# A change to a kernel

A Trainium2 kernel in raw Bass. Each change is traced through the code before it is run; then its result is given, and at the end why.

## The inputs

From the reference program:

~~~python
D_MODEL = 1024
BATCH = 1
SEQ = 512
DEPTH = 2
CHUNK = 64
Q_BLOCK = 128
ROPE_THETA = 10000.0
EPS = 1e-6
NEG_INF = -1e30
A_HEADS = 8
A_KV_HEADS = 2
A_HEAD_DIM = 64
A_WINDOW = 128
A_WIN_CHUNKS = A_WINDOW // CHUNK
MLA_HEADS = 8
MLA_Q_RANK = 256
MLA_KV_RANK = 128
MLA_NOPE = 64
MLA_ROPE = 32
MLA_V = 64
FOX_HEADS = 8
FOX_HEAD_DIM = 64
N_BRANCH = 3
BRANCH_WIDTH = 512
P_HEADS = 8
P_NKEYS = 128
P_EXPERTS = P_NKEYS * P_NKEYS
P_DKEY = 128
P_HALF = P_DKEY // 2
P_TOPK = 16
P_TOKEN_BLOCK = 128
IN_SIZES = (A_HEADS * A_HEAD_DIM, A_KV_HEADS * A_HEAD_DIM, A_KV_HEADS * A_HEAD_DIM,
            MLA_Q_RANK, MLA_KV_RANK, MLA_ROPE,
            FOX_HEADS * FOX_HEAD_DIM, FOX_HEADS * FOX_HEAD_DIM, FOX_HEADS * FOX_HEAD_DIM, FOX_HEADS,
            N_BRANCH * D_MODEL)
IN_COLS = sum(IN_SIZES)
kernel_name = "hybrid_chunk_causal_swa_mla_fox_peer"
~~~

The reference program's inputs, by name, type and shape:

~~~text
x: float32 [1, 512, 1024]
c: float32 [1, 1024]
w_ada: float32 [2, 1024, 6144]
b_ada: float32 [2, 6144]
norm1_g: float32 [2, 1024]
norm2_g: float32 [2, 1024]
w_in: float32 [2, 1024, 5800]
b_gate: float32 [2, 3072]
b_forget: float32 [2, 8]
swa_sink: float32 [2, 8]
swa_qnorm: float32 [2, 64]
swa_knorm: float32 [2, 64]
mla_q_norm: float32 [2, 256]
mla_w_q_up: float32 [2, 256, 768]
mla_kv_norm: float32 [2, 128]
mla_w_kv_up: float32 [2, 128, 1024]
mla_qnorm: float32 [2, 96]
mla_knorm: float32 [2, 96]
fox_qnorm: float32 [2, 64]
fox_knorm: float32 [2, 64]
w_branch: float32 [2, 3, 512, 1024]
w_out: float32 [2, 1024, 1024]
peer_w_q: float32 [2, 1024, 1024]
peer_sub_keys: float32 [2, 2, 128, 64]
peer_u: float32 [2, 16384, 1024]
peer_v: float32 [2, 16384, 1024]
~~~

## The kernel

This version passes the check below. Parts that the changes do not touch are left out, as marked.

~~~python
from contextlib import ExitStack
import numpy as np
import concourse.bass as bass
from concourse import mybir
F32 = mybir.dt.float32
F32R = mybir.dt.float32r
BF16 = mybir.dt.bfloat16
U32 = mybir.dt.uint32
ALU = mybir.AluOpType
ACT = mybir.ActivationFunctionType
AX = mybir.AxisListType
ds = bass.ds
LAYERS = 2
D = 1024
T = 512
KT = D // 128
TT = T // 128
# ... lines 18 to 25 left out
TOKENS = 32
SPARSE = 128
DENSE = T - SPARSE
# ... lines 29 to 33 left out
COLUMNS = {"query": 6, "select": 12, "route": 24, "rest": 8}
# ... lines 35 to 93 left out
    def __init__(self, sem, per_step, credit=8):
        self.sem = sem
# ... lines 96 to 102 left out
    def at(self, stage, layer, step, n):
        return layer * self.per_layer + step * self.per_step.get(stage, 0) + (self.base[stage] + n)
# ... lines 105 to 107 left out
    def begin(self, stage, layer, step, start=0):
# ... lines 109 to 120 left out
    def end(self, without=0):
# ... lines 122 to 125 left out
VECTOR_LINKS = {"ada": 1, "norm1": 1, "swa_kv": 4, "swa": 27, "mla_c": 6, "mla": 12, "fox": 8, "gates": 4, "norm2": 1,
                "query": 82, "select": 51}
PREPARE_LINKS = {"swa": 2, "mla": 4, "fox": 0}
SCALAR_LINKS = {"norm1": 1, "mla_c": 2, "norm2": 1}
def build_trunk(nc, x_t, stream, vecs, consts, c_t, gate_tiles, z_dram, tab_u, tab_v, u_rows, v_rows, out_t, route_dram, act_dram, layers=LAYERS):
    stages = PHASES
    ctx = ExitStack()
    with ctx:
        def sb(name, shape, dt=F32):
            return ctx.enter_context(nc.sbuf_tensor(name, shape, dt))
        def sem(name):
            return ctx.enter_context(nc.semaphore(name))
        signals = []
        def signal(name, per_step, credit=8):
            signals.append(Signal(sem(name), per_step, credit))
            return signals[-1]
        C = sb("C", [128, CONST_COLS])
        V = sb("V", [128, VEC_COLS])
        ident16 = sb("ident16", [128, 128], BF16)
        masks16 = sb("masks16", [128, 512], BF16)
        xT = sb("xT", [128, KT, T])
        W = sb("W", [128, SLOTS, 1024])
        modT = sb("modT", [128, 6 * KT])
        gain = sb("gain", [128, 2 * KT])
        spare = sb("spare", [128, 4, 16])
        gq = sb("gq", [128, 3])
        ident_r = sb("ident_r", [128, 128], F32R)
# ... lines 153 to 155 left out
        arena = mixer_memory.enter_context(nc.sbuf_tensor("arena", [128, ARENA], F32))
        gate_raw = mixer_memory.enter_context(nc.sbuf_tensor("gate_raw", [128, STEP_GATES, 1024], F32))
        z_in = gate_raw[:].rearrange("p a n -> p (a n)").rearrange("p (g t) -> p g t", t=T)
        at = [0]
# ... lines 160 to 177 left out
        v_cur = carve(T, [TT, 128])
# ... lines 179 to 197 left out
        shared = 2 * 4 * 1024 + 2 * DENSE
        at[0] = shared
        q_peer = carve(2 * T, [2, T])
        sval_cur = carve(2 * TT * 2 * 16, [2, TT, 2, 16])
        sidx_cur = carve(2 * TT * 2 * 16, [2, TT, 2, 16], U32)
        rest = carve(8 * 128, [8, 128])
        sval = carve(TT * HEADS * 32, [TT, HEADS, 2, 16])
        sidx = carve(TT * HEADS * 32, [TT, HEADS, 2, 16])
# ... lines 206 to 212 left out
        at[0] = shared
        route = [carve(128 * TOKENS, [128, TOKENS]) for _ in range(2)]
        cand = carve(HEADS * 256, [HEADS, 256])
        onehot16 = carve(HEADS * 256, [HEADS * 16, 16])
        pickT = carve(3 * DENSE, [3, DENSE])
        oh_i = cand.rearrange("p h (b i) -> p (h b) i", i=128).rearrange("p (b t) i -> p b t i", t=4)
        oh_g = onehot16.rearrange("p n c -> p (n c)").rearrange("p (b t i) -> p b t i", b=4, t=4)
# ... lines 220 to 224 left out
        assert at[0] <= ARENA, at[0]
        mixer_memory.close()
        h_lo = sb("h_lo", [128, KT, T], F32R)
        h_parts = [sb("h_hi", [128, KT, T], F32R), h_lo]
        u_parts = [sb("u_hi", [128, 4, 1024], F32R), sb("u_lo", [128, 4, 1024], F32R)]
        act_out = sb("act_out", [128, 2, DENSE])
        a_parts = [sb("a_hi", [128, 4, DENSE], F32R), sb("a_lo", [128, 4, DENSE], F32R)]
        act_in = sb("act_in", [128, 2, 4, DENSE])
        g_cur = sb("g_cur", [128, 2, DENSE // TOKENS, 4 * TOKENS])
# ... lines 234 to 239 stand in the diff
        PS += [ctx.enter_context(nc.psum_tensor(f"bank{i}", [128, 512], F32)) for i in (6, 7)]
        P0, S0, T0, O0, NS = PS[0:2], PS[2:4], PS[4:6], PS[6], PS[7]
        def cst(name):
            a, w = CONST[name]
            return C[:, a:a + w]
        def vec(name):
            a, w = VEC[name]
            return V[:, a:a + w]
# ... lines 248 to 258 left out
        held = sem("held")
# ... lines 260 to 296 left out
        per_column = {n: len(TILES[n][1]) for n in COLUMNS}
# ... lines 298 to 303 left out
        act_stored = [Signal(sem(f"act_stored{b}"), {n: 8 * w for n, w in COLUMNS.items()}, credit=16) for b in range(2)]
        key_scores = signal("key_scores", {"query": 2})
        key_scores_read = signal("key_scores_read", {"query": 2})
        pick_shifted = signal("pick_shifted", {"select": 1})
        pick_exp = signal("pick_exp", {"select": 1})
        picks_ready = signal("picks_ready", {"select": 3})
        picks_turned = signal("picks_turned", {"picked": 1})
        picks_copied = signal("picks_copied", {"picked": 1})
        Q = DENSE // 2 // 4
        QUADS = {}
        first = 0
        for n in range(COLUMNS["route"]):
            width = 0 if n >= 22 else 3 if n % 5 == 4 else 2
# ... lines 317 to 323 stand in the diff
        route_copied = signal("route_copied", {"route": Q})
        route_stored = [Signal(sem(f"route_stored{b}"), {"route": 48}, credit=16) for b in range(2)]
        h_hi_done = sem("h_hi_done")
        h_lo_done = sem("h_lo_done")
        act_loaded = [signal(f"act_loaded{b}", {"down": 16}, credit=0) for b in range(2)]
        g_loaded = [signal(f"g_loaded{b}", {"down": 16}, credit=0) for b in range(2)]
        weighted = signal("weighted", {"down": DOWN})
        a_hi_done = signal("a_hi_done", {"down": DOWN})
        a_lo_done = signal("a_lo_done", {"down": DOWN})
# ... lines 333 to 345 left out
        vector_chain = signal("vector_chain", VECTOR_LINKS)
# ... lines 347 to 349 left out
        def enter(eng, stage, layer):
            eng.wait_ge(boundary, (layer * nstage + stages.index(stage)) * 4 + 1)
# ... lines 352 to 372 left out
        def norms(stage):
            if stage == "swa_kv":
                return [([0], 128, 64, [vec("swa_k")], [k_cur[:, 0, :]], cst("block64"), "a")]
            if stage == "swa":
                return [([0], 128, 64, [gq[:, 0:1]], [q_next["swa"][:, 0, :]], cst("block64"), "a")]
            if stage == "mla_c":
                return [([0, 1], 128, 256, [vec("cq")[:, 0:1], vec("cq")[:, 1:2]],
                         [c_lat[:, 0, :], c_lat[:, 1, :]], cst("ones"), None),
                        ([2], 128, 128, [vec("ckv")], [c_lat[:, 2, :]], cst("ones"), None)]
            if stage == "mla":
                return [([2 * e + k], 96, 96, [(gq[:, 1:2], vec("mla_k"))[k]],
                         [(q_next, k_next)[k]["mla"][:, e, :]], cst("ones"), "b")
                        for e in range(2) for k in range(2)]
            return [([k], 128, 64, [(gq[:, 2:3], vec("fox_k"))[k]], [(q_next, k_next)[k]["fox"][:, 0, :]],
                     cst("block64"), None) for k in range(2)]
# ... lines 388 to 395 left out
        def column(stage, step, n):
            return step * COLUMNS[stage] + (FIRST_COLUMN[stage] + n - (QUERY_TILES if stage == "query" else 0))
# ... lines 398 to 409 left out
        def _(sp):
# ... lines 411 to 415 left out
            with sp.Fori(0, layers) as layer:
# ... lines 417 to 420 left out
                for stage in [s for s in STAGES if s in TILES and s not in EXPERT_STAGES]:
# ... lines 422 to 432 left out
                    with sp.Fori(0, steps) as step:
                        for n, slot in enumerate(slots):
                            if stage == "gates" and n < 2:
                                sp.wait_ge(gate_open.sem, gate_open.at("gates", layer, step, 3 * n + 3 - 6))
                                sp.dma_start(z_in[:, 3 * n:3 * n + 3, :].rearrange("p g t -> p (g t)"),
                                             z_dram[:, ds(step * (6 * T) + n * (3 * T), 3 * T)]).then_inc(z_loaded[n].sem, 16)
# ... lines 439 to 446 left out
                sp.wait_ge(tile_used.sem, layer * tile_used.per_layer + (max(tenant.values()) + 1))
                sp.sem_inc(held, 1)
                for stage in COLUMNS:
# ... lines 450 to 458 left out
                def load_down(step, first=False):
                    for n, slot in enumerate(TILES["down"][1]):
                        h = n // 4
                        if n % 4 == 0:
                            sp.wait_ge(a_lo_done.sem, a_lo_done.at("down", layer, step, n + 4 - DOWN))
                            sp.dma_start(act_in[:, h].rearrange("p n t -> p (n t)"),
                                         act_dram[:, ds(step * (DOWN * DENSE) + n * DENSE, 4 * DENSE)]
                                         ).then_inc(act_loaded[h].sem, 16)
                            sp.dma_start(g_cur[:, h], route_dram[:, :, ds(step * (DOWN * TOKENS) + n * TOKENS, 4 * TOKENS)]
                                         ).then_inc(g_loaded[h].sem, 16)
                        if first and n < 4:
                            sp.wait_ge(col_lo.sem, col_lo.at("rest", layer, 0, COLUMNS["rest"] + n + 1 - 4))
# ... lines 471 to 473 left out
                for b in range(2):
                    sp.wait_ge(route_stored[b].sem, route_stored[b].at("route", layer, STEPS["route"] - 1, 48))
# ... lines 476 to 489 left out
        def _(pe):
# ... lines 491 to 536 left out
            def values(stage, layer, step, n, w, act, off, pitch, kts, src=0):
                bank = proj_bank(stage, layer, step, n)
                for t in range(TT):
                    for k in range(kts):
                        last = mm(bank[:, t * 128:(t + 1) * 128], act[:, src + k, t * 128:(t + 1) * 128],
                                  w[:, k * pitch + off:k * pitch + off + 128], start=(k == 0), stop=(k == kts - 1))
                last.then_inc(tile_used.sem, 1)
# ... lines 544 to 621 left out
            def prepare(stage, layer, step, source=None):
# ... lines 623 to 636 left out
                if stage == "mla":
                    w = tile("mla", layer, step, 0)[0]
                    def up(n):
# ... lines 640 to 646 left out
                        else:
                            mm(bank[0:64, :], w[:, 384 + 64 * e:448 + 64 * e], c_lat[:, 2, :], start=True, stop=True)
                            mm(bank[64:96, :], cst("ident")[64:96, 64:96], k_rot[64:96, :],
                               start=True, stop=True, skip_group_check=True).then_inc(proj_ready.sem, 1)
                    return [(0, do(up, 0)), (1, do(up, 1)), (2, sums_of(0)), (2, sums_of(1)),
                            (3, rotate(0)), (3, rotate(1)), (4, do(up, 2)), (4, do(up, 3)),
                            (5, sums_of(2)), (5, sums_of(3)), (6, rotate(2)), (6, rotate(3)),
                            (7, do(values, "mla", layer, step, 4, w, c_lat, 512, 0, 1, src=2))]
                def up(n):
# ... lines 656 to 658 left out
                    else:
                        values("fox", layer, step, 2, w, hT, 0, 128, KT)
# ... lines 661 to 671 left out
            with pe.Fori(0, layers) as layer:
# ... lines 673 to 680 left out
                if "swa_kv" in stages:
# ... lines 682 to 685 left out
                    values("swa_kv", layer, 0, 1, w, hT, 0, 128, KT)
# ... lines 687 to 707 left out
                if "gates" in stages:
                    enter(pe, "gates", layer)
                    with pe.Fori(0, 4) as step:
                        for g in range(6):
# ... lines 712 to 715 left out
                            last = project(PS[2 + g % 2][:], wb[:, (g % 2) * 512:(g % 2) * 512 + 512], oT[i], kts=4)
                            last.then_inc((branch_ready if g % 2 == 0 else tile_used).sem, 1)
                    leave(pe)
                if "w_out" in stages:
                    enter(pe, "w_out", layer)
                    with pe.Fori(0, 2) as step:
                        for n in range(4):
                            w = load_wait("w_out", layer, step, n)
                            pe.wait_ge(mixed.sem, earlier(mixed, "w_out", layer, step, n, 4))
                            project(PS[n][:], w, mixT).then_inc(tile_used.sem, 1)
# ... lines 726 to 728 left out
                if "experts" in stages:
                    enter(pe, "experts", layer)
                    def product(stage, step, n, first=False, quad=None):
# ... lines 732 to 734 left out
                        if quad is not None and QUADS[n]:
                            beside = dict(zip((3, 7) if len(QUADS[n]) == 2 else (2, 5, 7), [[q] for q in QUADS[n]]))
                        t0, width = (0, T) if is_query(stage, n) else (SPARSE, DENSE)
                        for k in range(KT):
# ... lines 739 to 741 left out
                            last = product3(PS[6 + n % 2][:, 0:width],
# ... lines 743 to 748 left out
                    def score_keys(step, e):
                        pe.wait_ge(col_read.sem, col_read.at("query", layer, step, e + 1))
                        pe.wait_ge(key_scores_read.sem, key_scores_read.at("query", layer, step, e - 1))
                        for c in range(2):
                            for t in range(TT):
                                last = mm(PS[2 + 2 * e + c][:, t * 128:(t + 1) * 128],
# ... lines 755 to 757 left out
                    def turn_picks(step):
                        pe.wait_ge(picks_ready.sem, picks_ready.at("select", layer, step, 3))
                        pe.wait_ge(picks_copied.sem, picks_copied.at("picked", layer, step - 1, 0))
                        for n in range(3):
                            last = nc.tensor.transpose(PS[2][:, n * 128:(n + 1) * 128], pick[:, n, :], cst("ident"))
# ... lines 763 to 771 left out
                    def select(step, former=None):
                        for n in range(12):
                            product("select", step, n)
# ... lines 775 to 782 left out
                                          start=(p == 0), stop=(p == 1))
                        last.then_inc(h_turned, 1)
                    for n in range(12):
                        product("select", 0, n)
                        if n == 5:
                            turn_h()
                    select(1)
                    with pe.Fori(2, TT) as step:
                        select(step, step - 1)
# ... lines 792 to 797 stand in the diff
                                      start=True, stop=True)
                        last.then_inc(route_product.sem, 1)
                    turn_picks(TT - 1)
                    with pe.Fori(0, STEPS["route"]) as step:
                        for n in range(COLUMNS["route"]):
                            product("route", step, n, quad=quad)
                    for n in range(COLUMNS["rest"]):
                        product("rest", 0, n)
                    def outputs(step, first=False, last_step=False):
                        for j in range(DOWN):
# ... lines 808 to 810 left out
                            for i, bank in enumerate(DENSE_BANKS):
                                t0, d0 = i // 2 * 128, i % 2 * 512
                                if opens and i == 0:
                                    pe.wait_ge(route_copied.sem, route_copied.at("route", layer, STEPS["route"] - 1, Q))
# ... lines 815 to 818 left out
                                last = product3(PS[bank][:], [a[:, j % 4, t0:t0 + 128] for a in a_parts],
# ... lines 820 to 829 left out
                    for k in range(KT):
                        last = nc.tensor.transpose(pair[:, k * 128:(k + 1) * 128],
                                                   gathered_rows[:, 0, k * 128:(k + 1) * 128], cst("ident"))
                    last.then_inc(sparse_turned, 1)
                    for i, bank in enumerate(DENSE_BANKS):
                        pe.wait_ge(y_copied, layer * 6 + (i + 1))
                        pe.sem_inc(held, 1)
                        for c in range(4):
                            d0 = i % 2 * 512 + c * 128
                            last = nc.tensor.transpose(PS[bank][:, c * 128:(c + 1) * 128],
                                                       gathered_rows[:, 1 + i // 2, d0:d0 + 128], cst("ident"))
# ... lines 841 to 843 left out
        def _(act):
            chain = Chain(act, scalar_chain)
            fn = nc.scalar.activation
            def stream_norm(stage, layer):
                enter(act, stage, layer)
                chain.begin(stage, layer, 0)
                for k in range(KT):
                    if k >= 2:
                        act.wait_ge(square_sums.sem, square_sums.at(stage, layer, 0, k - 1))
                    fn(sq[:, k % 2, :], xT[:, k, :], ACT.Square).then_inc(squares.sem, 1)
                act.wait_ge(square_sums.sem, square_sums.at(stage, layer, 0, KT))
                chain.link(fn(lnv[:, 0, :], NS[:], ACT.Ln, bias=cst("eps"), scale=1.0 / D))
                fn(rstd[:, 0, :], lnv[:, 0, :], ACT.Exp, scale=-0.5).then_inc(stream_rstd.sem, 1)
                b = 0 if stage == "norm1" else 3 * KT
                for k in range(KT):
                    act.wait_ge(stream_scaled.sem, stream_scaled.at(stage, layer, 0, k + 1))
                    fn(hT[:, k, :], hT[:, k, :], ACT.Identity, bias=modT[:, b + k:b + k + 1])
                chain.end()
                leave(act)
            def square(stage, layer, step, n, parts, slot):
                proj_wait(act, stage, layer, step, n)
                fn(sq[0:parts, slot % 2, :], P0[n % 2][0:parts, :], ACT.Square).then_inc(proj_squared.sem, 1)
# ... lines 866 to 870 left out
            def log_mean(stage, layer, step, u):
                tiles_, parts, width, _, _, _, rot = norms(stage)[u]
                act.wait_ge(proj_sums.sem, proj_sums.at(stage, layer, step, u + 1))
                fn(lnv[0:parts, u % 2, :], NS[0:parts, :], ACT.Ln, bias=cst("eps")[0:parts, :], scale=1.0 / width
                   ).then_inc(sums_read.sem, 1)
            def inverse_rms(stage, layer, step, u):
# ... lines 877 to 880 left out
                fn(rstd[0:parts, u % 2, :], lnv[0:parts, u % 2, :], ACT.Exp, scale=-0.5).then_inc(proj_rstd.sem, 1)
# ... lines 882 to 889 left out
            def attention(stage, layer, step, beside=()):
                units = [(e, i) for e in range(2) for i in range(TT)]
                def expo(u):
# ... lines 893 to 896 left out
                    if stage == "swa":
                        fn(stat[:, 16 + u:17 + u], sinks[:, e:e + 1], ACT.Exp, bias=nm)
                    fn(probs[:, u % 2, 0:width], S0[u % 2][:, 0:width], ACT.Exp, bias=nm,
                       accum_out=stat[:, 8 + u:9 + u]).then_inc(probs_ready.sem, 1)
                def copy(u):
# ... lines 902 to 905 left out
                    fn(probsT[:, u % 2, 0:width], T0[u % 2][:, 0:width], ACT.Copy).then_inc(turned_copied.sem, 1)
                def keep_gates(after):
                    for i in gates_after(stage, after):
                        act.wait_ge(gate_done.sem, gate_done.at(stage, layer, step, i + 1))
                        act.wait_ge(z_stored[i].sem, z_stored[i].at(stage, layer, step, 0))
                        fn(mixT[:, i, :], GATE_BANK[stage][:], ACT.Copy).then_inc(z_copied.sem, 1)
# ... lines 912 to 934 left out
            fn(ident16[:], cst("ident"), ACT.Copy).then_inc(setup_done, 1)
            fn(masks16[:], C[:, CONST["mask_own_chunks"][0]:CONST["mask_own_chunks"][0] + 512], ACT.Copy
               ).then_inc(setup_done, 1)
            fn(ident_r[:], cst("ident"), ACT.Copy).then_inc(setup_done, 1)
            act.wait_ge(x_loaded, 16)
            with act.Fori(0, layers) as layer:
                if "ada" in stages:
                    enter(act, "ada", layer)
                    act.wait_ge(vecs_loaded, layer * 32 + 32)
                    fn(c_silu, c_rows, ACT.Sigmoid).then_inc(cond_sigmoid, 1)
# ... lines 945 to 947 left out
                for stage in ("swa_kv", "swa", "mla_c", "mla", "fox"):
# ... lines 949 to 953 left out
                    else:
# ... lines 955 to 959 left out
                        if stage == "mla_c":
                            act.wait_ge(vector_chain.sem, vector_chain.at(stage, layer, 0, 2))
                            chain.link(fn(fgt[0:8, 2, :], fgt[0:8, 1, :], ACT.Exp, scale=-1.0))
                            chain.link(fn(fgt[0:8, 2, :], fgt[0:8, 2, :], ACT.Ln, bias=cst("one")[0:8, :]))
# ... lines 964 to 966 left out
                if "gates" in stages:
                    enter(act, "gates", layer)
                    with act.Fori(0, 4) as step:
                        act.wait_ge(bias_copied.sem, bias_copied.at("gates", layer, step, 1))
                        for g in range(6):
# ... lines 972 to 974 left out
                            fn(sig[:, g % 2, :], z_in[:, g, :], ACT.Sigmoid, bias=gate_b[:, g:g + 1]).then_inc(gate_open.sem, 1)
# ... lines 976 to 981 left out
                if "experts" in stages:
                    enter(act, "experts", layer)
                    for k in range(KT):
                        fn(h_parts[0][:, k, :], hT[:, k, :], ACT.Copy).then_inc(h_hi_done, 1)
                    def lead(stage, step, n):
# ... lines 987 to 989 left out
                        fn(u_parts[0][:, u_buffer(stage, n), :], raw, ACT.Copy).then_inc(col_hi.sem, 1)
                    def read_query(step, n):
                        act.wait_ge(col_done.sem, col_done.at("query", layer, step, n + 1))
                        act.wait_ge(key_scores.sem, key_scores.at("query", layer, step, n - 1))
                        fn(q_peer[:, n, :], PS[6 + n % 2][:], ACT.Copy).then_inc(col_read.sem, 1)
                    def read_column(stage, step, n):
# ... lines 996 to 998 left out
                        fn(act_out[:, n % 2, :], PS[6 + n % 2][:, 0:DENSE], ACT.Gelu).then_inc(col_read.sem, 1)
                        act.wait_ge(col_read.sem, col_read.at(stage, layer, step, n + 1))
                        act.dma_start(act_dram[:, ds(column(stage, step, n) * DENSE, DENSE)], act_out[:, n % 2, :]
                                      ).then_inc(act_stored[n % 2].sem, 16)
                    def exponentials(step):
                        act.wait_ge(pick_shifted.sem, pick_shifted.at("select", layer, step, 1))
                        t2 = top.rearrange("p h k -> p (h k)")
                        fn(t2, t2, ACT.Exp).then_inc(pick_exp.sem, 1)
# ... lines 1007 to 1022 left out
                    columns("select", 0)
                    with act.Fori(1, TT) as step:
                        columns("select", step, former=step - 1)
                    def copy_routes(step, n):
                        for q in QUADS[n]:
                            group = q // 8
                            b = group % 2
                            act.wait_ge(route_product.sem, route_product.at("route", layer, step, q + 1))
                            if q % 8 == 0:
                                act.wait_ge(route_stored[b].sem, route_stored[b].at("route", layer, step, 16 * (group // 2)))
                            t0 = q % 8 * 4
                            fn(route[b][:, :, t0:t0 + 4], PS[q % 3][:].rearrange("p (t j) -> p j t", t=4), ACT.Copy
                               ).then_inc(route_copied.sem, 1)
                            if q % 8 == 7:
                                act.wait_ge(route_copied.sem, route_copied.at("route", layer, step, q + 1))
# ... lines 1038 to 1050 stand in the diff
                            act.wait_ge(row_used.sem, row_used.at("late", layer, 0, 8))
                            act.sem_inc(held, 1)
                            fn(dots, dots, ACT.Gelu).then_inc(sparse_gelu, 1)
                        read_column("rest", 0, n - 2)
                    def lead_down(step, j):
                        raw, loaded, value = tile("down", layer, step, j)
                        act.wait_ge(loaded, value)
                        act.wait_ge(col_done.sem, col_done.at("down", layer, step, j - 3))
                        fn(u_parts[0][:, j % 4, :], raw, ACT.Copy).then_inc(col_hi.sem, 1)
                    def round_weighted(step, j):
                        act.wait_ge(weighted.sem, weighted.at("down", layer, step, j + 1))
                        act.wait_ge(col_done.sem, col_done.at("down", layer, step, j - 3))
                        fn(a_parts[0][:, j % 4, :], act_in[:, j // 4, j % 4, :], ACT.Copy).then_inc(a_hi_done.sem, 1)
# ... lines 1064 to 1066 left out
                    for b in range(2):
                        act.wait_ge(route_stored[b].sem, route_stored[b].at("route", layer, STEPS["route"] - 1, 48))
# ... lines 1069 to 1081 left out
                    for i, bank in enumerate(DENSE_BANKS):
# ... lines 1083 to 1087 left out
                        fn(gathered_rows[:, 1 + i // 2, i % 2 * 512:i % 2 * 512 + 512], PS[bank][:], ACT.Copy
# ... lines 1089 to 1094 left out
        def _(pool):
# ... lines 1096 to 1099 left out
            with pool.Fori(0, layers) as layer:
                for stage in stages:
# ... lines 1102 to 1105 left out
                    def pass_gates(where, step, first, more):
                        for i in range(STEP_GATES):
# ... lines 1108 to 1113 left out
                            nc.gpsimd.dma_start(z_dram[:, ds((step * STEP_GATES + (first + i)) * T, T)], mixT[:, i, :]
# ... lines 1115 to 1125 left out
                    if stage == "experts":
# ... lines 1127 to 1143 left out
                        for n in range(12):
                            lower("select", 0, n)
                        pool.wait_ge(rows_ready, (layer + 1) * 2)
                        pool.sem_inc(held, 1)
                        for step in range(1, TT):
                            for n in range(12):
                                lower("select", step, n)
# ... lines 1151 to 1153 left out
                        for c in range(2 * COLUMNS["route"] + COLUMNS["rest"]):
                            if c < 2 * COLUMNS["route"]:
                                lower("route", c // COLUMNS["route"], c % COLUMNS["route"])
                            else:
                                lower("rest", 0, c - 2 * COLUMNS["route"])
# ... lines 1159 to 1169 left out
        def _(dve):
            chain = Chain(dve, vector_chain)
            chain.held = held
            stt, tt, ts = nc.vector.scalar_tensor_tensor, nc.vector.tensor_tensor, nc.vector.tensor_scalar
            def modulation(stage, layer, step, n, m):
# ... lines 1175 to 1177 left out
                stt(mod_product, w, 1.0, c_silu, ALU.mult, ALU.mult, accum_out=mod_sum[:, m:m + 1]
                    ).then_inc(mod_summed.sem, 1)
            def add_bias(stage, layer, step, first):
                dve.wait_ge(mod_summed.sem, mod_summed.at(stage, layer, step, KT))
                chunk = ds((step + first) * KT, KT)
                chain.link(tt(modT[:, chunk], mod_sum, V[:, chunk], ALU.add))
            def stream_norm(stage, layer):
# ... lines 1185 to 1189 left out
                chain.link(stt(g, sc, 1.0, vec("norm1" if n1 else "norm2"), ALU.add, ALU.mult))
                dve.wait_ge(stream_rstd.sem, stream_rstd.at(stage, layer, 0, 1))
                for k in range(KT):
                    stt(hT[:, k, :], xT[:, k, :], g[:, k:k + 1], rstd[:, 0, :], ALU.mult, ALU.mult
# ... lines 1194 to 1251 left out
            def attention(stage, layer, step, o, beside=()):
                units = [(e, i) for e in range(2) for i in range(TT)]
                def maxi(u):
# ... lines 1255 to 1258 left out
                    if stage == "swa":
                        chain.link(nc.vector.tensor_reduce(nm, S0[u % 2][:, 0:width], AX.X, ALU.max))
                        ts(nm, nm, sinks[:, e:e + 1], -1.0, ALU.max, ALU.mult).then_inc(max_ready.sem, 1)
# ... lines 1262 to 1264 left out
                def scale(u):
# ... lines 1266 to 1291 left out
                nc.vector.tensor_copy(o[:, ds(step, 1), :].rearrange("p a t -> p (a t)"), O0[:]
# ... lines 1293 to 1313 left out
            with dve.Fori(0, layers) as layer:
                if "ada" in stages:
                    enter(dve, "ada", layer)
                    dve.wait_ge(cond_sigmoid, layer + 1)
                    tt(c_silu, c_rows, c_silu, ALU.mult).then_inc(cond_ready, 1)
# ... lines 1319 to 1329 left out
                for stage in ("swa_kv", "swa", "mla_c", "mla", "fox"):
# ... lines 1331 to 1335 left out
                    else:
                        step = 0
                        chain.begin(stage, layer, step)
                        if stage == "swa_kv":
                            for n, (name, dim) in enumerate((("swa_q", 64), ("mla_q", 96), ("fox_q", 64))):
                                chain.mark(ts(gq[:, n:n + 1], vec(name), float(dim) ** -0.5, None, ALU.mult))
                            norm(stage, layer, step, 0)
                            copy_values(stage, layer, step, 1)
                        if stage == "mla_c":
                            norm(stage, layer, step, 0)
                            proj_wait(dve, stage, layer, step, 4)
                            chain.link(ts(fgt[0:8, 0, :], T0[0][0:8, :], vec("b_forget")[0:8, :], None, ALU.add))
                            chain.mark(stt(fgt[0:8, 1, :], fgt[0:8, 0, :], -1.0, fgt[0:8, 0, :], ALU.mult, ALU.max))
# ... lines 1349 to 1353 left out
                            chain.link(nc.vector.tensor_tensor_scan(cst("fq")[0:8, :], cst("fk")[0:8, :], fgt[0:8, 3, :],
                                                                    0.0, ALU.mult, ALU.add))
                            chain.mark(ts(cst("fk")[32:40, :], cst("fq")[0:8, :], -1.0, None, ALU.mult))
                            chain.mark(nc.vector.tensor_copy(cst("fq")[64:72, :], cst("fq")[0:8, :]))
                            ts(cst("fk")[96:104, :], cst("fq")[0:8, :], -1.0, None, ALU.mult).then_inc(proj_drained.sem, 1)
                        chain.end()
                    leave(dve)
                if "gates" in stages:
                    enter(dve, "gates", layer)
                    with dve.Fori(0, 4) as step:
                        chain.begin("gates", layer, step)
                        nc.vector.tensor_copy(gate_b[:, 0:6], V[:, ds(VEC["b_gate"][0] + step * 6, 6)]
                                              ).then_inc(bias_copied.sem, 1)
                        for g in range(6):
# ... lines 1368 to 1373 left out
                            tt(gated[:, g % 2, :], sig[:, g % 2, :], PS[2 + g % 2][:], ALU.mult).then_inc(branch_gated.sem, 1)
                            dve.wait_ge(branch_gated.sem, branch_gated.at("gates", layer, step, g + 1))
                            y = mixT[:, ds(2 * step + e, 1), :].rearrange("p a t -> p (a t)")
# ... lines 1377 to 1382 left out
                if "w_out" in stages:
                    enter(dve, "w_out", layer)
                    with dve.Fori(0, 2) as step:
                        for n in range(4):
                            dve.wait_ge(tile_used.sem, tile_used.at("w_out", layer, step, n + 1))
                            xk = xT[:, ds(step * 4 + n, 1), :].rearrange("p a t -> p (a t)")
                            stt(xk, PS[n][:], modT[:, ds(2 * KT + step * 4 + n, 1)], xk, ALU.mult, ALU.add
# ... lines 1390 to 1393 left out
                if "experts" in stages:
# ... lines 1395 to 1399 left out
                    with dve.Fori(0, 4) as step:
                        chain.begin("query", layer, step)
                        for e in range(2):
                            cells = [(t, c) for t in range(TT) for c in range(2)]
                            def cell(t, c):
                                return PS[2 + 2 * e + c][:, t * 128:(t + 1) * 128], sval_cur[:, e, t, c, :], sidx_cur[:, e, t, c, :]
# ... lines 1406 to 1424 left out
                            sv = sval.rearrange("p t h c k -> p t h (c k)")[:, :, ds(2 * step + e, 1), :]
                            si = sidx.rearrange("p t h c k -> p t h (c k)")[:, :, ds(2 * step + e, 1), :]
                            chain.mark(nc.vector.tensor_copy(sv.rearrange("p t h n -> p t (h n)"),
                                                             sval_cur[:, e].rearrange("p t c k -> p t (c k)")))
                            nc.vector.tensor_copy(si.rearrange("p t h n -> p t (h n)"),
                                                  sidx_cur[:, e].rearrange("p t c k -> p t (c k)")
                                                  ).then_inc(key_scores_read.sem, 1)
                            dve.wait_ge(key_scores_read.sem, key_scores_read.at("query", layer, step, e + 1))
                            chain.settle_for_search()
                        chain.end()
# ... lines 1435 to 1440 stand in the diff
                    def row_wait(k):
                        where, at_step, i = gather_place(k)
                        landed = row_gathered[k % GATHERS]
                        dve.wait_ge(landed.sem, landed.at(where, layer, at_step, 16 * (i // GATHERS + 1)))
                    def sparse_up(k):
                        row_wait(k)
                        stt(gather_slot(k), gather_slot(k), 1.0, pair[:], ALU.mult, ALU.mult, accum_out=dots[:, k:k + 1]
                            ).then_inc(row_used.sem, 1)
                    def select(step, former=None, sparse=()):
                        chain.begin("select", layer, step)
                        sv = sval[:, ds(step, 1)].rearrange("p a h c k -> p (a h) c k")
                        si = sidx[:, ds(step, 1)].rearrange("p a h c k -> p (a h) c k")
# ... lines 1453 to 1474 left out
                        chain.mark(ts(pos_part[:, 0, :], p2, 4, None, ALU.logical_shift_right))
                        chain.link(ts(pos_part[:, 1, :], p2, 15, None, ALU.bitwise_and))
                        chain.link(nc.vector.tensor_copy(pos_f.rearrange("p a n -> p (a n)"),
                                                         pos_part.rearrange("p a n -> p (a n)")))
                        for half in range(2):
                            chain.link(tt(onehot16, pos_f[:, half, :].unsqueeze(2).broadcast_to([128, 128, 16]),
                                          cst("iota")[:, 0:16].unsqueeze(1).broadcast_to([128, 128, 16]), ALU.is_equal))
                            o4 = onehot16.rearrange("p (h k) c -> p h k c", h=HEADS)
                            chain.link(tt(o4, o4, si[:, :, half, :].unsqueeze(2).broadcast_to([128, HEADS, 16, 16]),
                                          ALU.mult))
                            if half == 0 and former is not None:
                                copy_picks(former)
                            nc.vector.tensor_reduce(pick[:, half, :], onehot16, AX.X, ALU.add).then_inc(picks_ready.sem, 1)
                            dve.wait_ge(picks_ready.sem, picks_ready.at("select", layer, step, half + 1))
                        if not isinstance(step, int):
                            pass
                        elif step == 0:
                            stt(row_f, pick[:, 0, :], float(KEYS), pick[:, 1, :], ALU.mult, ALU.add).then_inc(rows_ready, 1)
                            dve.wait_ge(rows_ready, layer * 2 + 1)
                            dve.sem_inc(held, 1)
                            ts(row, row_f, vec("row_base"), None, ALU.add).then_inc(rows_ready, 1)
                        for k in sparse:
                            sparse_up(k)
                        dve.wait_ge(pick_exp.sem, pick_exp.at("select", layer, step, 1))
                        chain.link(nc.vector.tensor_reduce(esum[:, 0, :], top, AX.X, ALU.add))
                        chain.link(nc.vector.reciprocal(esum[:, 1, :], esum[:, 0, :]))
                        tt(pick[:, 2, :].rearrange("p (h k) -> p h k", h=HEADS), top,
                           esum[:, 1, :].unsqueeze(2).broadcast_to([128, HEADS, 16]), ALU.mult).then_inc(picks_ready.sem, 1)
                        chain.end()
                    select(0)
                    dve.wait_ge(picks_ready.sem, picks_ready.at("select", layer, 0, 3))
# ... lines 1506 to 1509 left out
                    for step in range(1, TT):
                        select(step, step - 1 if step > 1 else None, range(8 * (step - 1), 8 * step))
                    dve.wait_ge(iota_placed, layer + 1)
                    dve.sem_inc(held, 1)
                    for step in range(2):
                        for q in range(Q):
                            if step == 0 and q == 2:
                                copy_picks(TT - 1)
                                dve.wait_ge(picks_copied.sem, picks_copied.at("picked", layer, 2, 1))
                                dve.sem_inc(held, 1)
                            elif step == 0 and q == 0:
                                dve.wait_ge(picks_copied.sem, picks_copied.at("picked", layer, 1, 1))
                                dve.sem_inc(held, 1)
                            dve.wait_ge(route_product.sem, route_product.at("route", layer, step, q - 3))
                            four = step * (DENSE // 2) + 4 * q
# ... lines 1525 to 1531 stand in the diff
                            sparse_up(24 + Q * step + q)
                    for k in range(24 + 2 * Q, SPARSE):
                        sparse_up(k)
                    dve.wait_ge(row_used.sem, row_used.at("late", layer, 0, 8))
                    dve.sem_inc(held, 1)
                    nc.vector.memset(pair[:], 0.0).then_inc(sparse_weights, 1)
                    dve.wait_ge(sparse_gelu, layer + 1)
                    dve.sem_inc(held, 1)
                    tt(weight, dots, share, ALU.mult).then_inc(sparse_weights, 1)
                    dve.wait_ge(sparse_weights, (layer + 1) * 3)
                    dve.sem_inc(held, 1)
                    def sparse_down(step, j):
# ... lines 1544 to 1546 left out
                        stt(pair[:], gather_slot(j), weight[:, ds(step * 8 + j, 1)], pair[:], ALU.mult, ALU.add
                            ).then_inc(row_used.sem, 1)
                    def weigh(step, j):
# ... lines 1550 to 1554 left out
                        tt(a3, a3, g_cur[:, h, :, (j % 4) * TOKENS:(j % 4 + 1) * TOKENS], ALU.mult).then_inc(weighted.sem, 1)
# ... lines 1556 to 1577 left out
                    def add_output(k, t0, y):
                        x = xT[:, k, t0:t0 + 128]
                        stt(x, y, modT[:, 5 * KT + k:5 * KT + k + 1], x, ALU.mult, ALU.add)
# ... lines 1581 to 1584 left out
                    for i, bank in enumerate(DENSE_BANKS):
                        dve.wait_ge(y_turned, layer * 6 + (i + 1))
                        dve.sem_inc(held, 1)
                        for c in range(4):
                            add_output(i % 2 * 4 + c, SPARSE + i // 2 * 128, PS[bank][:, c * 128:(c + 1) * 128])
                    leave(dve)
    assert not MISCOUNTED, MISCOUNTED
def lay_constants():
# ... lines 1593 to 1626 left out
    put("iota", np.tile(np.arange(128), (128, 1)))
# ... lines 1628 to 1733 left out
def build(nc, arrays, **options):
# ... lines 1735 to 1737 left out
    route = nc.dram_tensor("route_scratch", (128, DENSE // TOKENS, 128 * TOKENS), F32, kind="Internal").ap()
# ... lines 1739 to 1742 left out
~~~

## The check

Each version is built for the chip and then run in the instruction-level simulator with its race detector on. The run must end, and the outputs must be finite and agree with the reference within bounds. A version can fail by a data race, a semaphore race, a deadlock, NaN or inf, wrong values, a read of memory that it has not written, or a refusal by the build. The simulator fills memory that was never written with NaN and refuses most reads of bytes that still belong to an earlier tile. The race detector takes semaphore waits and drains, with what follows from them, as order. Queue order serves between TensorE's matmuls and transposes, except in the row-tile case below; on another engine it does not order a compute instruction's write after an earlier compute instruction's read, whatever the distance. It also counts as data races, when nothing orders them, two engines on one PSUM bank and 32-partition quadrant, reads included; two matmuls from different row tiles of one tiling mode into one bank and quadrant; and two Pool instructions in which different Q7 cores both read or both write the same 16 partitions, the cores being counted from each operand's start partition. A wait on an engine's compute instruction covers its earlier compute instructions. Most reads of SBUF or PSUM bytes last written under another tensor's name are refused, padding included.

## Change 1, to the kernel above

~~~diff
--- before.py
+++ after.py
@@ -234,6 +234,7 @@
         assert shared + 16 * DENSE <= shared + 2 * 128 * TOKENS + 2 * HEADS * 256
         sb("selection", [128, ARENA - shared - (4 * 2 + 8 + 8) * DENSE])
         gathered_rows = sb("gathered_rows", [128, 6, D])
+        minus_share = sb("minus_share", [128, DENSE])
         PS = [ctx.enter_context(nc.psum_tensor(f"bank{i}", [128, 512], F32)) for i in range(4)]
         pair = ctx.enter_context(nc.psum_tensor("banks4and5", [128, 1024], F32))
         PS += [pair[:, 0:512], pair[:, 512:1024]]
@@ -317,7 +318,10 @@
             QUADS[n] = list(range(first, first + width))
             first += width
         assert first == Q, first
+        HALVED = [quads[i] for quads in QUADS.values() for i in range(len(quads)) if i < 2]
         iota_placed = sem("iota_placed")
+        distances = signal("distances", {"route": 2 * len(HALVED)})
+        onehots_a = signal("onehots_a", {"route": len(HALVED)})
         onehots_i = signal("onehots_i", {"route": Q})
         onehots_g = signal("onehots_g", {"route": Q})
         route_product = signal("route_product", {"route": Q})
@@ -792,6 +796,8 @@
                     def quad(step, q):
                         pe.wait_ge(onehots_i.sem, onehots_i.at("route", layer, step, q + 1))
                         pe.wait_ge(onehots_g.sem, onehots_g.at("route", layer, step, q + 1))
+                        if q in HALVED:
+                            pe.wait_ge(onehots_a.sem, onehots_a.at("route", layer, step, HALVED.index(q) + 1))
                         pe.wait_ge(route_copied.sem, route_copied.at("route", layer, step, q - 2))
                         for t in range(4):
                             last = mm(PS[q % 3][:, t * 128:(t + 1) * 128], oh_i[:, q % 4, t, :], oh_g[:, q % 4, t, :],
@@ -1038,13 +1044,33 @@
                                 act.dma_start(route_dram[:, ds(step * 6 + group, 1), :].rearrange("p a n -> p (a n)"),
                                               route[b].rearrange("p j t -> p (j t)")
                                               ).then_inc(route_stored[b].sem, 16)
+                    def weighted_onehots(step, q):
+                        nth = HALVED.index(q)
+                        act.wait_ge(route_product.sem, route_product.at("route", layer, step, q - 3))
+                        four = step * (DENSE // 2) + 4 * q
+                        for t in range(2, 4):
+                            fn(oh_g[:, q % 4, t, :], cst("iota"), ACT.Abs, bias=pickT[:, 1, ds(four + t, 1)], scale=-1.0
+                               ).then_inc(distances.sem, 1)
+                        for t in range(2, 4):
+                            act.wait_ge(distances.sem, distances.at("route", layer, step, 2 * nth + t - 1))
+                            last = fn(oh_g[:, q % 4, t, :], oh_g[:, q % 4, t, :], ACT.Relu,
+                                      bias=pickT[:, 2, ds(four + t, 1)], scale=minus_share[:, ds(four + t, 1)])
+                        last.then_inc(onehots_a.sem, 1)
                     exponentials(TT - 1)
                     with act.Fori(0, STEPS["route"]) as step:
                         for n in range(COLUMNS["route"]):
+                            if n == COLUMNS["route"] - 2:
+                                act.wait_ge(picks_copied.sem, picks_copied.at("picked", layer, 2, 1))
+                                act.sem_inc(held, 1)
                             lead("route", step, n)
                             if n >= 2:
                                 copy_routes(step, n - 2)
                             read_column("route", step, n - 2)
+                            if n == 0:
+                                act.wait_ge(picks_ready.sem, picks_ready.at("select", layer, TT - 1, 3))
+                                act.sem_inc(held, 1)
+                            for q in QUADS[n][:2]:
+                                weighted_onehots(step, q)
                     for n in range(COLUMNS["rest"]):
                         lead("rest", 0, n)
                         if n == 4:
@@ -1435,6 +1461,7 @@
                     nc.vector.tensor_copy(PS[3][:, 0:128], cst("iota")).then_inc(iota_placed, 1)
                     def copy_picks(step):
                         dve.wait_ge(picks_turned.sem, picks_turned.at("picked", layer, step - 1, 1))
+                        ts(minus_share[:, ds((step - 1) * 128, 128)], PS[2][:, 256:384], -1.0, None, ALU.mult)
                         nc.vector.tensor_copy(pickT[:, :, ds((step - 1) * 128, 128)],
                                               PS[2][:, 0:384].rearrange("p (n t) -> p n t", n=3)
                                               ).then_inc(picks_copied.sem, 1)
@@ -1525,7 +1552,7 @@
                             iota = PS[3][:, 0:128]
                             tt(oh_i[:, q % 4], pickT[:, 0, four:four + 4].unsqueeze(2).broadcast_to([128, 4, 128]),
                                iota.unsqueeze(1).broadcast_to([128, 4, 128]), ALU.is_equal).then_inc(onehots_i.sem, 1)
-                            for t in range(4):
+                            for t in range(2 if q in HALVED else 4):
                                 last = ts(oh_g[:, q % 4, t, :], iota, pickT[:, 1, four + t:four + t + 1],
                                           pickT[:, 2, four + t:four + t + 1], ALU.is_equal, ALU.mult)
                             last.then_inc(onehots_g.sem, 1)
~~~

### Trace

1. Hunks in order.
- Allocation: `minus_share`, [128, 384] fp32, after `gathered_rows`; 1536 bytes a partition.
- Signals: list `HALVED`; `distances` with 2 per halved quad, `onehots_a` with 1.
- PE `quad`: an extra wait on `onehots_a` if q is in `HALVED`.
- ACT: `weighted_onehots` writes `oh_g[:, q % 4, 2:4, :]` and reads `cst("iota")`, `pickT` and `minus_share`; waits on `picks_copied` at n = 22 and `picks_ready` at n = 0, each with a `held` increment.
- DVE `copy_picks`: a `ts` from `PS[2][:, 256:384]` into `minus_share`.
- DVE route loop: only t = 0, 1 for halved quads.

2. Counts. Q = 384 / 2 / 4 = 48. Columns 4, 9, 14, 19 carry 3 quads, the 18 others below 22 carry 2, and 22 and 23 carry none: 12 + 36 = 48, which the assert confirms. `HALVED` takes two quads from each of 22 columns: 44. Per step `distances` needs 88 and `onehots_a` 44. The ACT loop runs `QUADS[n][:2]` in the same ascending order, so `HALVED.index(q)` is the order of issue. Counts agree.

3. Space and semaphores. The growth is 1536 bytes a partition and two semaphores. `ARENA`, `SLOTS` and `CONST_COLS` are left out, so no total can be formed; small growth.

4. Arithmetic. Abs gives |pick − iota|, as scale is -1.0 and bias is `pickT[:, 1, ...]`. Relu gives max(0, share − share · distance). Distance 0 gives share; distance 1 gives exactly 0 in the fused multiply-add; larger distances are negative and give 0. Could share be negative? `pick[:, 2, :]` is an exponential times the reciprocal of a sum of exponentials, so no. The result equals the DVE form `is_equal` then `mult` with the same rows 1 and 2. The Trainium skill's ScalarE page states that the affine is one multiply-add with a single rounding, and that scale and bias may be [128,1] per-partition pointers. It lists relu and abs as filler in every table set, so Gelu costs nothing in correctness here.

5. Operand legality. `ds(four + t, 1)` has a register offset on ACT because `step` is a Fori variable. DVE already takes `modT[:, ds(2 * KT + step * 4 + n, 1)]` as a pointer scalar inside a Fori, with dynamic input and output beside it. In the Relu only scale and bias are dynamic; `oh_g` is static. No printed ACT line has this form for both pointers, so a small doubt about the build remains. Offsets stay in range: step 1, q = 46 (the last halved quad, second of column 21), gives four = 192 + 184 = 376, plus 3 = 379, below 384.
 q = 46 check: column 21 is the last with quads; they are 46 and 47, so the largest offset is 192 + 188 + 3 = 383. Correcting the quad number, the bound still holds.

6. First writes of the inputs. `copy_picks(1)` runs in select(2), `copy_picks(2)` in select(3), `copy_picks(3)` at route step 0, q = 2. ACT in step 0 reads tokens 0 to 191, written by the first two. ACT waits for `picks_ready.at("select", layer, TT - 1, 3)`, the last increment of select(3), which comes later on DVE than both copies. Step 1 reads 192 to 383, of which 256 up come from `copy_picks(3)`. Does ACT wait? At n = 22 of step 0 it waits on `picks_copied.at("picked", layer, 2, 1)`, before step 1 begins. The `ts` into `minus_share` precedes the `tensor_copy` that increments, so it is covered. Both rows are written before the read.

7. `PS[2]` in `copy_picks`. The added `ts` follows the `picks_turned` wait, and PE overwrites the bank only after `picks_copied`, incremented by the later DVE instruction. Columns 256:384 are the transposed n = 2, the share. Both reads are DVE's; the bank gets no new engine.

8. `oh_g` aliases `onehot16`, which select(3) uses. The last DVE use there is the half = 1 `tensor_reduce`; the n = 0 wait for the third `picks_ready` covers it before quad 0 is written.

9. Slot reuse of `oh_g`. For q = 4 ACT waits for route_product count 1, that is quad 0, which used slot 0. For q = 20 it waits for 17, that is quad 16. In step 1, q = 0 waits for 48 − 3 = 45 in all, covering quad 44, slot 0. PE quad q−4 itself waited on `onehots_g` and, if halved, on `onehots_a`, so writes by the other engine to the slot are ordered too. Non-halved quad 10 (third of column 4): DVE writes t = 2, 3 of slot 2 after the wait for count 7, that is quad 6, whose matmul followed ACT's Relu. Closed both ways. In one quad DVE's t 0, 1 and ACT's t 2, 3 are disjoint bytes.

10. ACT on itself. Relu for t waits for `2 * nth + t - 1`: t = 2 needs 2·nth + 1, t = 3 needs 2·nth + 2, the increments of the matching Abs. Last: nth = 43 gives 88. The t = 3 Relu's `onehots_a` covers the t = 2 one. PE sees complete tiles.

11. Deadlock. PE reaches quad q in column n, and waits on ACT's column n after `lead(n)`, `copy_routes(n - 2)` and `read_column(n - 2)`. Those need PE columns up to n − 2, already done. ACT's own wait needs quad q−4: q = 0 none; column 5 has 11 and 12, needing 7 (column 3) and 8 (column 4); column 6 has 13 and 14, needing 9 and 10 (column 4). All lie in earlier PE columns, whose `lead` and one-hots ACT has issued. Column 21 needs 42 and 43, in column 19. No cycle among ACT, PE and those waits.

12. Can the n = 0 wait cycle through DVE? DVE's select(3) needs `pick_exp`, from `exponentials(TT - 1)`, issued by ACT before the route loop; `picks_turned` for block 2, which PE issues in its select loop; and gathered rows 16 to 23. Pool's gather placement is left out; the select columns precede the route columns on Pool, and no printed line makes those gathers depend on route column 1. At n = 22, DVE's q = 2 needs `turn_picks(TT - 1)`, which PE issues before its route loop.

13. Across layers, `minus_share` is rewritten only after `enter`, `leave` and the select stage of the next layer. `held` increments copy the pattern ACT already uses after a bare wait.

14. Weighing. The riskiest access is ACT's write into `oh_g`, aliasing `onehot16` and shared with DVE by slot; the `picks_ready` wait and `route_product.at(..., q - 3)` close it, and PE's `onehots_a` wait closes the read. The remaining doubts are unseen: the SBUF total, the register-held scale and bias on ACT, and Pool's gather placement. The forecast is that the version should pass.

Verdict before the run: it passes the check (chance of passing: 77 in 100).

### Result

The version passed the check. It also gave the right result on a Trainium2 chip.

## Why change 1 passed

A near version failed with a data race:

~~~text
RaceCondition: Single-core race (core 0)
WRITE(arena) without proper synchronization with prior op READ(arena) which is DVE instruction #1229, but this WRITE is only synchronized with DVE instructions through #1225.
Prior Instruction I-17469 : DVE TensorReduce wait:S[vector_chain]>=R[DVE_tmp_17466] out=[dt.float32@arena_set+14464:[[23040, 128], [1, 128]]] in=[dt.float32@arena_set+19200:[[23040, 128], [16, 128], [1, 16]]] op=AluOpType.add axis=AxisListType.X  update:S[picks_ready]++1
[cut]
~~~

From that version to this one:

~~~diff
--- before.py
+++ after.py
@@ -1058,6 +1058,4 @@
                         last.then_inc(onehots_a.sem, 1)
                     exponentials(TT - 1)
-                    act.wait_ge(picks_copied.sem, picks_copied.at("picked", layer, 1, 1))
-                    act.sem_inc(held, 1)
                     with act.Fori(0, STEPS["route"]) as step:
                         for n in range(COLUMNS["route"]):
@@ -1069,4 +1067,7 @@
                                 copy_routes(step, n - 2)
                             read_column("route", step, n - 2)
+                            if n == 0:
+                                act.wait_ge(picks_ready.sem, picks_ready.at("select", layer, TT - 1, 3))
+                                act.sem_inc(held, 1)
                             for q in QUADS[n][:2]:
                                 weighted_onehots(step, q)
~~~

The easiest place to break is the first ACT write into `oh_g`, a view of `onehot16`. DVE is still using that buffer in select(3): the `tt` with `is_equal`, the multiply by `si`, then `tensor_reduce(pick[:, half, :], onehot16, ...)`.

The near version waited before the loop for `picks_copied.at("picked", layer, 1, 1)`. That increment comes from `copy_picks(former)`, issued at half 0 before the half 0 reduce, so it covers no reduce of select(3).

The message shows this. The earlier read is a DVE `TensorReduce` that updates `picks_ready`, at arena offset 19200. `shared` is 8192 + 768 = 8960; two `route` buffers add 8192 and `cand` 2048, which makes 19200, the start of `onehot16`. The write is synchronized only through #1225, the reduce is #1229. The message is cut before the writer, which is likely the Abs into `oh_g`; it does not name the half.

Now ACT waits for `picks_ready.at("select", layer, TT - 1, 3)`, incremented after both reduces. By the check's rule a wait on an engine's compute instruction covers its earlier compute instructions, so this also covers `copy_picks(2)`, which the old wait served. Later slots are held by `route_product.at("route", layer, step, q - 3)`.

The trace in hindsight. The forecast was right. Step 8 decided it: the third `picks_ready` comes after the half = 1 reduce, which is the order that the near version lacked. Step 6 adds that the same wait covers both copies.

Step 5 is false at "q = 46 (the last halved quad, second of column 21)". Columns 0 to 20 hold 46 quads, so 46 is the first of column 21 and 47 the last; the largest index is 192 + 188 + 3 = 383. The step's next lines correct this, and the bound holds.

Step 13 is false where it puts the rewrite of `minus_share` after the select stage of the next layer: `copy_picks(1)` rewrites it inside select(2), as step 6 has it. The `leave` and `enter` that step 13 names still come before that write.

The result settles the SBUF total of step 3, the register-held scale and bias of step 5, and the Pool order doubted in step 12. Steps 3, 11 and 12 leaned on left-out lines: the totals, the waits in `lead`, and the gather placement.

To carry over. When work moves to another engine and writes a buffer that aliases an earlier stage's scratch, check that its first wait comes after the last read of that scratch, and not merely after the producer of its own inputs.
